# A change to a kernel

A Trainium2 kernel in raw Bass. Each change is traced through the code before it is run; then its result is given, and at the end why.

## The inputs

From the reference program:

~~~python
D_MODEL = 1024
BATCH = 1
SEQ = 512
DEPTH = 1
CHUNK = 64
Q_BLOCK = 128
HEAD_DIM = 64
N_HEADS_SB = 8
N_HEADS_FOX = 8
D_SB = N_HEADS_SB * HEAD_DIM
D_FOX = N_HEADS_FOX * HEAD_DIM
N_BRANCH = 2
IN_SIZES = (D_SB, D_SB, D_SB, D_SB,
            D_FOX, D_FOX, D_FOX, D_FOX,
            N_HEADS_FOX,
            N_BRANCH * D_MODEL)
D_IN = sum(IN_SIZES)
EPS = 1e-6
NEG_BIG = -1e30
N_MEM = 256
MIX_WIDTH = D_MODEL
DA_WIDTH = MIX_WIDTH // 2
CV_WIDTH = MIX_WIDTH - DA_WIDTH
DA_HEADS = 4
DA_VDIM = DA_WIDTH // DA_HEADS
DA_QKDIM = DA_VDIM // 2
ROT_DIM = DA_QKDIM // 4
ROPE_THETA = 500000.0
CV_KERNEL = 31
X_HEADS = 4
X_HEAD_DIM = D_MODEL // X_HEADS
D_FF = 2816
FFN_KERNEL = 3
Q_COLS = DA_HEADS * 2 * DA_QKDIM
K_COLS = DA_HEADS * 2 * DA_QKDIM
V_COLS = DA_HEADS * DA_VDIM
CV_COLS = 2 * CV_WIDTH
IN_COLS = Q_COLS + K_COLS + V_COLS + CV_COLS
_drawn_inputs = setup_inputs
def setup_inputs(seed=0):
    out = dict(first_inputs(seed))
    for name, value in second_inputs(seed + 1).items():
        if name != "x":
            out[name + "_2"] = value
    return out
def setup_inputs(seed=0):
    import zlib
    import numpy as np
    out = dict(_drawn_inputs(seed))
    spreads = {}
    factors = {'norm_g': 5.564,
     'b_gate': 8.0,
     'norm_mix_g_2': 3.1,
     'lam_q1_2': 8.0,
     'lam_k1_2': 2.839,
     'subln_g_2': 5.929,
     'cv_dw_b_2': 3.525,
     'cv_ln_g_2': 6.006,
     'cv_ln_b_2': 6.723,
     'norm_cross_g_2': 8.0,
     'norm_mem_g_2': 8.0,
     'norm_ffn_g_2': 3.988,
     'norm_final_g_2': 2.855}
    for name, (base, spread) in spreads.items():
        noise = np.random.default_rng([zlib.crc32(name.encode()), seed]).standard_normal(out[name].shape)
        drawn = base * np.exp(spread * noise) if base else spread * noise
        out[name] = __import__('jax').numpy.asarray(drawn.astype(out[name].dtype))
    for name, factor in factors.items():
        out[name] = (out[name] * factor).astype(out[name].dtype)
    return out
~~~

## The kernel

This version passes the check below. Parts that the changes do not touch are left out, as marked.

~~~python
from contextlib import ExitStack
import numpy as np
import concourse.bass as bass
from concourse import mybir
F32 = mybir.dt.float32
F32R = mybir.dt.float32r
BF16 = mybir.dt.bfloat16
I32 = mybir.dt.int32
ALU = mybir.AluOpType
ACT = mybir.ActivationFunctionType
AX_X = mybir.AxisListType.X
P = 128
T = 512
D = 1024
KC = 8
M = 256
# ... lines 17 to 19 left out
U = 1024
# ... lines 21 to 24 left out
POFF = {}
_o = 0
for _n, _w in PARAMS:
    POFF[_n] = _o
    _o += _w
NPAR = _o
# ... lines 31 to 75 left out
class Queue:
    def __init__(self, name):
        self.name, self.n, self.items, self.seen, self.sem = name, 0, [], {}, None
    def __call__(self, f, *waits, sig=True):
# ... lines 80 to 84 left out
    def wait(self, *waits):
        for w in waits:
# ... lines 87 to 91 left out
            src, n = w
# ... lines 93 to 95 left out
    def dma(self, line, f, *waits):
        self.wait(*waits)
        line.n += 16
        self.items.append((f, line, 16))
        return (line, line.n)
    def emit(self, eng):
        for f, src, n in self.items:
            if f is None:
                eng.wait_ge(src.sem, n)
            else:
                ins = f(eng)
                if src is not None:
                    ins.then_inc(src.sem, n)
class Line:
    def __init__(self, name):
        self.name, self.n, self.sem = name, 0, None
class Temps:
    def __init__(self, tiles):
        self.tiles, self.i, self.last, self.held = tiles, 0, [None] * len(tiles), set()
    def take(self):
        k = self.i % len(self.tiles)
        self.i += 1
        assert k not in self.held
        self.held.add(k)
        return k, self.tiles[k], self.last[k]
    def give(self, k, *tokens):
        self.last[k] = list(tokens)
        self.held.discard(k)
def build(nc, args, order=None):
    names = []
    plan_only = order is None
    raw_n = 4
    spl_n = 4
    if not plan_only:
        units, par, con, msk, xin, memin, posin, lamin, out = args
# ... lines 131 to 141 left out
    with st:
        RAW = [at(f"raw{i}", [P, U], F32) for i in range(raw_n)]
# ... lines 144 to 152 left out
        par_sb = at("par_sb", [P, NPAR], F32)
        sm = at("sm", [P, 96], F32)
        stat = at("stat", [P, 64], F32)
        nrm = at("nrm", [P, 96], F32)
        sq0 = off[0]
        CV = [at(f"cvt{i}", [P, T], F32, sq0 + 2048 + 4096 * i) for i in range(2)]
        SQh = [at(f"sqh{i}", [P, T], F32R) for i in range(2)]
        SQl = [at(f"sql{i}", [P, T], F32R) for i in range(2)]
        base = off[0]
        X = at("x", [P, KC, T], F32)
# ... lines 163 to 185 left out
        MA = at("ma", [P, U], F32, a1)
# ... lines 187 to 189 left out
        CT = at("ct", [P, T], F32)
        STb = at("stb", [P, T], F32)
        cp0 = off[0]
        CP = at("cp", [P, 4, T + 30], F32)
        ac0 = off[0]
        AC = at("ac", [P, 4, T], F32)
        V2h = at("v2h", [P, 4, T], F32R)
        V2l = at("v2l", [P, 4, T], F32R)
        dq0 = off[0]
        DQh, DQl, DKh, DKl = ([None] * 2 for _ in range(4))
# ... lines 200 to 215 left out
        Oh = at("oh", [P, KC, T], F32R)
        Ol = at("ol", [P, KC, T], F32R)
        MTh = at("mth", [P, KC, M], F32R)
        MTl = at("mtl", [P, KC, M], F32R)
# ... lines 220 to 223 left out
        MRB = at("mrb", [P, M], F32)
        CPh = at("cph", [P, 2, T], F32R)
        CPl = at("cpl", [P, 2, T], F32R)
        MEMT = at("memt", [P, KC, M], F32, ymem)
        off[0] = b2
        NZ = 10
        ZH = at("zh", [P, NZ, T], F32R)
        ZL = at("zl", [P, NZ, T], F32R)
        CB = [at(f"cb{i}", [P, T + 2], F32) for i in range(4)]
        if not plan_only:
            PS = [nc.alloc_psum_tensor(f"ps{i}", [P, T], F32) for i in range(8)]
        pe, act, dve, pool, sp = (Queue(n) for n in ("pe", "act", "dve", "pool", "sp"))
        l_raw = [Line(f"l_raw{i}") for i in range(raw_n)]
        l_mk0, l_mk1, l_x, l_x2, l_mem, l_con, l_par, l_pos, l_lam, l_out = (
            Line(n) for n in ("l_mk0", "l_mk1", "l_x", "l_x2", "l_mem", "l_con", "l_par", "l_pos", "l_lam", "l_out"))
        l_msk = [l_mk0, l_mk1]
        lines = l_raw + l_msk + [l_x, l_x2, l_mem, l_con, l_par, l_pos, l_lam, l_out]
        def con_f(name, w=128):
            o = CONSTS.index(name) * 128
            return con_raw[:, o:o + w]
        def con_r(name):
            o = CONSTS.index(name) * 128
            return conr[:, o:o + 128]
        CO = len(CONSTS) * 128
        def pcol(name, j=0, rows=P):
            return par_sb[0:rows, POFF[name] + j:POFF[name] + j + 1]
        def a_fn(o, i, func, *w, scale=1.0, bias=None, accum=None):
            def f(e):
                k = {} if accum is None else {"accum_out": accum()}
                k["scale"] = scale() if callable(scale) else scale
                if bias is not None:
                    k["bias"] = bias() if callable(bias) else bias
                return e.activation(o(), i(), func, **k)
            return act(f, *w)
        def tt(q, o, a, b, op, *w):
            return q(lambda e: e.tensor_tensor(o(), a(), b(), op), *w)
# ... lines 260 to 262 left out
        def ts(q, o, a, s1, s2, op0, op1, *w):
            def f(e):
                x1 = s1() if callable(s1) else s1
                x2 = s2() if callable(s2) else s2
                if op1 is None:
                    return e.tensor_scalar(o(), a(), x1, None, op0)
                return e.tensor_scalar(o(), a(), x1, x2, op0, op1)
            return q(f, *w)
        def cp(q, o, i, *w):
            return q(lambda e: e.tensor_copy(o(), i()), *w)
        def as32(f):
            return lambda: f().bitcast(F32)
        def split_ps(h, l, src, *w, scale=None):
            if scale is None:
                a = a_fn(h, src, ACT.Copy, *w)
                b = tt(dve, l, src, as32(h), ALU.subtract, a, *w)
            else:
                a = a_fn(h, src, ACT.Copy, *w, scale=scale)
                b = stt(l, src, scale, as32(h), ALU.mult, ALU.subtract, a, *w)
            return a, b
        def split_sb(h, l, src, *w, lo=None):
            a = cp(dve, h, src, *w)
            b = tt(lo or dve, l, src, as32(h), ALU.subtract, a, *w)
            return a, b
        state = {"dma": 0, "split": 0, "use": 0}
        raw_free = [None] * raw_n
# ... lines 289 to 291 left out
        def send(j):
            s = j % raw_n
            raw_tok[j] = sp.dma(l_raw[s], lambda e, s=s, j=j: e.dma_start(RAW[s][:, :], units[j]),
                                raw_free[s])
# ... lines 296 to 342 left out
        def use_raw(name):
            if plan_only:
                names.append(name)
                return 0, None, 0
            j = state["use"]
            assert order[j] == name, (order[j], name)
            state["use"] += 1
            return j % raw_n, raw_tok[j], j
        def used_raw(j, tok):
            if plan_only:
                return
            raw_free[j % raw_n] = [tok]
            pump(j)
            ahead()
        def mm(o, l, r, start, stop, *w, sig=False, skip=False):
            return pe(lambda e: e.matmul(o(), l(), r(), start=start, stop=stop, skip_group_check=skip),
                      *w, sig=sig)
        def mm3(o, lh, ll, rh, rl, first, last, wh=(), wl=(), sig=False):
            mm(o, lh, rh, first, False, *wh)
            mm(o, lh, rl, False, False, *wl)
            return mm(o, ll, rh, False, last, sig=sig)
        bank = [None] * 8
        class Chunk:
            def __init__(self, name, b, rh, rl, n=T, nk=KC, rtok=None, ks=None):
                self.a = (name, b, rh, rl, n, nk, rtok, ks or tuple(range(nk)))
            def half(self, part):
                name, b, rh, rl, n, nk, rtok, order_k = self.a
                if part == 0:
# ... lines 371 to 374 left out
                ks = order_k[:nk // 2] if part == 0 else order_k[nk // 2:]
                tok = None
                for k in ks:
# ... lines 378 to 381 left out
                    mm(o, lh, lambda k=k: rh(k), k == order_k[0], False, ta, rt[0])
                    mm(o, lh, lambda k=k: rl(k), False, False, rt[1])
                    tok = mm(o, ll, lambda k=k: rh(k), False, k == order_k[-1], tb, sig=k == order_k[-1])
                if part == 1:
# ... lines 386 to 388 left out
            def both(self):
                self.half(0)
                return self.half(1)
        h_r = (lambda k: HH[:, k, :], lambda k: HL[:, k, :])
        h_tok = [(None, None)] * KC
        h_read = [None]
# ... lines 395 to 408 stand in the diff
        scr = [tmps]
        t_mk = []
        for g, w in ((0, 512), (1, 256)):
            i, t, _ = tmps.take()
            tm = None
            if not plan_only:
                tm = sp.dma(l_msk[g], lambda e, t=t, g=g: e.dma_start(t[:, :], msk[:, 512 * g:512 * g + 512]))
            t_mk.append(cp(dve, lambda g=g, w=w: MK[:, 512 * g:512 * g + w], lambda t=t, w=w: t[:, 0:w], tm))
            tmps.give(i, t_mk[-1])
        def mask(b, c0, r, which):
            o = lambda: PS[b][:, c0:c0 + 128]
            m0 = 256 if which == "s" else 512
            mm(o, lambda: MK[r:r + 64, 0:128], lambda: MK[r:r + 64, m0:m0 + 128], False, False, *t_mk)
            return mm(o, lambda: MK[r:r + 64, 128:256], lambda: MK[r:r + 64, m0 + 128:m0 + 256], False, True,
                      sig=True)
        def eps():
# ... lines 425 to 522 stand in the diff
                    ALU.mult, ALU.mult, lw, t_gs, t_rb)
            hi = a_fn(lambda k=k: HH[:, k, :], lambda t=t: t[:, :], ACT.Identity, a, t_sh,
                      bias=lambda k=k: sm[:, k:k + 1])
            lo = stt(lambda k=k: HL[:, k, :], lambda t=t: t[:, :], lambda k=k: sm[:, k:k + 1],
                     lambda k=k: HH[:, k, :].bitcast(F32), ALU.add, ALU.subtract, hi)
            tmps.give(i, lo)
            h_tok[k] = (hi, lo)
        x_read = h_tok[KC - 1][1]
        def vproj(name, dh, dl, wfree, scale=None, stok=None):
            toks = []
            for u in range(4):
                s, ta, tb, j = use((name, u))
                for t in range(4):
                    if u == 0:
                        pe.wait(bank[2 + t])
                    for kk in range(2):
                        k = 2 * u + kk
                        o = lambda t=t: PS[2 + t][:, :]
                        wh = lambda s=s, kk=kk: WH[s][:, kk * T:(kk + 1) * T]
                        wl = lambda s=s, kk=kk: WL[s][:, kk * T:(kk + 1) * T]
                        hh = lambda k=k, t=t: HH[:, k, t * 128:(t + 1) * 128]
                        hl = lambda k=k, t=t: HL[:, k, t * 128:(t + 1) * 128]
                        mm(o, hh, wh, k == 0, False, ta, h_tok[k][0])
                        mm(o, hh, wl, False, False, tb)
                        tok = mm(o, hl, wh, False, k == KC - 1, h_tok[k][1], sig=kk == 1)
                    if u == 3:
                        a, b = split_ps(lambda t=t: dh[:, t, :], lambda t=t: dl[:, t, :],
                                        lambda t=t: PS[2 + t][:, :], tok, wfree, stok,
                                        scale=None if scale is None else scale(t))
                        bank[2 + t] = [a, b]
                        toks.append((a, b))
                used(j, tok)
            return toks
# ... lines 556 to 558 left out
        def q_steps(br, c):
# ... lines 560 to 571 left out
            def fin_z():
                m = zc.half(1)
                z_tok[c] = a_fn(lambda: SZ[p][:, :], lambda: PS[0][:, :], ACT.Silu, m, z_free[p])
# ... lines 575 to 601 left out
        def qk_a(h):
            c, r, p = h // 2, 64 * (h % 2), (h // 2) % 2
            later = []
            for i in (3, 2, 1, 0):
# ... lines 606 to 624 left out
                x1 = stt(s1, s2, -16.0, o, ALU.mult, ALU.add, x4, w1)
                x2 = a_fn(s1, s1, ACT.Exp, x1, scale=0.125)
# ... lines 627 to 637 left out
        def mid_a(h):
            for i in (3, 2, 1, 0):
                b, n = 2 + i, T - 128 * i
                for j in range(3, i - 1, -1):
# ... lines 642 to 644 left out
                    mm(o, w, lambda j=j, nj=nj: SPh[:, OFF[j]:OFF[j] + nj], False, False, sp_tok[j][0], bank[b],
                       t_conr, skip=True)
                    m = mm(o, w, lambda j=j, nj=nj: SPl[:, OFF[j]:OFF[j] + nj], False, j == i, sp_tok[j][1],
                           skip=True, sig=j == i)
# ... lines 649 to 675 left out
        def f_steps():
            fc = Chunk(("f", 0), 1, *h_r, rtok=lambda k: h_tok[k])
            def fin():
# ... lines 679 to 686 left out
                x1 = a_fn(s1, s2, ACT.Abs, x0, w1)
                x2 = a_fn(s1, s1, ACT.Exp, x1, scale=-1.0)
# ... lines 689 to 727 left out
        pv_done = m
# ... lines 729 to 732 left out
        def softmax_tile(b, n, scale, t, w, tw):
# ... lines 734 to 737 left out
            x1 = dve(lambda e: e.tensor_reduce(col(cm)(), PS[b][:, 0:n], AX_X, ALU.max, negate=True), w, tw)
            x2 = ts(dve, col(cb), col(cm), scale, None, ALU.mult, None, x1)
# ... lines 740 to 743 left out
        def softmax_sum(x3, cols):
            cs, cr = cols
            return dve(lambda e: e.reciprocal(cr(), cs()), x3), cr
        pt_tok, pt2 = {}, {}
        def turn(b, nj, t, dh, dl, ready, wfree):
            for j in range(nj):
                m = pe(lambda e, j=j: e.transpose(PS[b][:, 128 * j:128 * j + 128], t[:, 128 * j:128 * j + 128],
                                                  con_f("ident")), ready, t_con, bank[b])
            src = lambda: PS[b][:, 0:128 * nj].rearrange("p (j t) -> p j t", j=nj)
            a, l = split_ps(dh, dl, src, m, wfree)
            bank[b] = [a, l]
            return m, a, l
        def sel(h):
            r = 64 * (h % 2)
            return conr[r:r + 40, CO + h:CO + h + 1].to_broadcast([40, 128])
        def qk_b(h):
            c, r, p = h // 2, 64 * (h % 2), (h // 2) % 2
            later = []
            for i in range(4):
# ... lines 763 to 768 left out
                mm(o, lambda: sel(h), lambda n=n: FT[r:r + 40, 0:n], False, False, f_tok[0], t_conr)
                m = mask(b, 128 * i, r, "f")
                k1, t1, w1 = tmps.take()
                x3, cols = softmax_tile(b, n, 0.125, t1, m, w1)
                later.append((i, n, k1, t1, x3, cols))
            for i, n, k1, t1, x3, cols in later:
                x4, rc = softmax_sum(x3, cols)
# ... lines 776 to 779 left out
        def mid_b(h):
            for i in range(4):
# ... lines 782 to 784 left out
                tmps.give(k1, m)
                pt2[i] = (a, l)
        def pv_b(h):
            c = h // 2
            b = 6 + h % 2
            for j in range(4):
                o = lambda j=j: PS[b][:, 128 * j:T]
                lh = lambda j=j: VBh[:, j, c * 128:(c + 1) * 128]
                ll = lambda j=j: VBl[:, j, c * 128:(c + 1) * 128]
                w = [[list(pt2[i]) for i in range(4)], list(vb[j]), bank[b]]
                m = mm3(o, lh, ll, lambda j=j: PTh[:, j, 128 * j:T], lambda j=j: PTl[:, j, 128 * j:T],
                        j == 0, j == 3, wh=w, sig=j == 3)
# ... lines 797 to 814 stand in the diff
            c = h // 2
            if h % 2 == 0:
                steps += q_steps("b", c + 1) if c < 3 else []
            mid_b(h)
            run(steps, 1)
            if h < 7:
                if h % 2 == 1:
                    run(steps, max(0, len(steps) - 2))
                qk_b(h + 1)
            m = pv_b(h)
            t = gate_y(h, m, VAh, VAl, pv_done)
# ... lines 826 to 833 stand in the diff
        def half_unit(name, b0, rh, rl, rtok, n=T):
            s, ta, tb, j = use(name)
            toks = []
            for g in range(2):
                pe.wait(bank[b0 + g])
                for k in range(4):
# ... lines 840 to 842 left out
                    tok = mm3(o, lh, ll, lambda k=k: rh(k), lambda k=k: rl(k), k == 0, k == 3,
                              wh=[ta, rtok(k)[0]], wl=[tb, rtok(k)[1]], sig=k == 3)
# ... lines 845 to 852 left out
        for u in range(4):
            ta = half_unit(("oa", u), 0, lambda k: YAh[:, k, :], lambda k: YAl[:, k, :], lambda k: ya_tok[k])
            tb = half_unit(("ob", u), 2, lambda k: VAh[:, k, :], lambda k: VAl[:, k, :], lambda k: yb_tok[k])
            for g in range(2):
                f = 2 * u + g
                ms = []
                for x in range(2):
# ... lines 860 to 862 left out
                    k1, t1, w1 = tmps.take()
                    sg = a_fn(lambda t1=t1: t1[:, :], lambda b=b: PS[b][:, :], ACT.Sigmoid, tok, w1, t_par,
                              bias=lambda x=x, f=f: pcol("b_gate", 8 * x + f))
                    bank[b] = [sg]
                    yb_, ty = (g, ta[g]) if x == 0 else (2 + g, tb[g])
                    pr = tt(dve, lambda t1=t1: t1[:, :], lambda t1=t1: t1[:, :], lambda yb_=yb_: PS[yb_][:, :],
# ... lines 869 to 872 left out
                s_ = tt(dve, lambda t1=t1: t1[:, :], lambda t1=t1: t1[:, :], lambda t2=t2: t2[:, :], ALU.add,
                        p1, p2)
                hi, lo = split_sb(lambda f=f: mgh(f), lambda f=f: mgl(f), lambda t1=t1: t1[:, :], s_, pv_done,
                                  lo=pool)
                tmps.give(k1, hi, lo)
                tmps.give(k2, s_)
                mg_tok[f] = (hi, lo)
        x_rd = [None] * KC
        x_tok = [None] * KC
        def residual(f, b, tok, gname, gate=None, wx=None, both=False):
            if gate is None:
                x = tt(dve, lambda: X[:, f, :], lambda: PS[b][:, :], lambda: X[:, f, :], ALU.add, tok, wx,
                       x_rd[f])
            else:
                x = stt(lambda: X[:, f, :], lambda: PS[b][:, :], gate, lambda: X[:, f, :], ALU.mult, ALU.add,
                        tok, wx)
            bank[b] = [x]
            if gname:
                g = (lambda: sm[:, 40 + f:41 + f]) if both else (lambda: pcol(gname, f))
                hi = a_fn(lambda: HH[:, f, :], lambda: X[:, f, :], ACT.Copy, x, h_read[0], scale=g)
                lo = stt(lambda: HL[:, f, :], lambda: X[:, f, :], g, lambda: HH[:, f, :].bitcast(F32),
                         ALU.mult, ALU.subtract, hi)
                h_tok[f] = (hi, lo)
            sq, add = square(lambda: X[:, f, :], x)
            x_rd[f] = [sq, hi] if gname else [sq]
            x_tok[f] = x
            if both:
                sq2, add2 = square(lambda: X[:, f, :], x, scale=lambda: pcol("final_g", f))
# ... lines 901 to 907 stand in the diff
            add = None
            chunks = [Chunk((name, f), f % (4 if lead else 2), rh, rl, rtok=rtok, ks=ks) for f in range(KC)]
            for f in range(lead):
                chunks[f].half(0)
            for f in range(KC):
                b = f % (4 if lead else 2)
# ... lines 914 to 918 left out
            warm(ACT.Sqrt)
            return add(7, "o1024", False, True)
        mg_read = (pe, pe.n)
        kp, tp, wp = tmps.take()
        ka, tag, wa = tmps.take()
        kk_, tk, wk = tmps.take()
        kl, tl, wl_ = tmps.take()
        if plan_only:
            t_pos = t_lam = None
        else:
            t_pos = sp.dma(l_pos, lambda e: e.dma_start(tp[:, :].bitcast(I32), posin), wp)
            t_lam = sp.dma(l_lam, lambda e: e.dma_start(tl[:, 0:256], lamin), wl_)
# ... lines 931 to 933 left out
        MAGIC = 12582912.0
        ang, kr, pv_ = lambda: tag[:, :], lambda: tk[:, :], lambda: tp[:, :]
        x0 = cp(dve, ang, lambda: tp[:, :].bitcast(I32), t_pos, wa)
        x1 = ts(dve, ang, ang, lambda: con_raw[:, CO + 8:CO + 9], None, ALU.mult, None, x0, t_con)
        x2 = ts(dve, kr, ang, float(1 / (2 * np.pi)), MAGIC, ALU.mult, ALU.add, x1, wk)
        x3 = ts(dve, kr, kr, MAGIC, None, ALU.subtract, None, x2)
# ... lines 940 to 943 left out
        x8 = a_fn(lambda: STb[:, :], ang, ACT.Sin, x7, mg_read)
        x9 = a_fn(kr, ang, ACT.Abs, x7)
        x10 = ts(dve, kr, kr, -1.0, float(np.pi / 2), ALU.mult, ALU.add, x9)
        x11 = a_fn(lambda: CT[:, :], kr, ACT.Sin, x10, mg_read)
        tmps.give(kp, x0)
        tmps.give(ka, x8, x9)
        tmps.give(kk_, x11)
        x0 = tt(dve, lambda: tl[:, 256:320], lambda: tl[:, 0:64], lambda: tl[:, 64:128], ALU.mult, t_lam)
        x1 = tt(dve, lambda: tl[:, 320:384], lambda: tl[:, 128:192], lambda: tl[:, 192:256], ALU.mult, t_lam)
        x2 = dve(lambda e: e.tensor_reduce(sm[:, 26:28], tl[:, 256:384].rearrange("p (a b) -> p a b", a=2), AX_X,
                                           ALU.add), x0, x1)
        x3 = a_fn(lambda: sm[:, 28:30], lambda: sm[:, 26:28], ACT.Exp, x2)
        x4 = tt(dve, lambda: sm[:, 30:31], lambda: sm[:, 29:30], lambda: sm[:, 28:29], ALU.subtract, x3)
        t_nl = ts(dve, lambda: sm[:, 24:25], lambda: sm[:, 30:31], -LAM_INIT, None, ALU.add, None, x4)
        t_sg = ts(dve, lambda: sm[:, 25:26], lambda: pcol("subln_g_2"), 1.0 - LAM_INIT, None, ALU.mult, None, t_par)
        tmps.give(kl, x2)
        t_fm = tt(dve, lambda: sm[:, 40:48], lambda: par_sb[:, POFF["final_g"]:POFF["final_g"] + 8],
                  lambda: par_sb[:, POFF["norm_mix_g_2"]:POFF["norm_mix_g_2"] + 8], ALU.mult, t_par)
        st_tok = out_proj("wo", mgh, mgl, lambda k: mg_tok[k], "norm_mix_g_2",
# ... lines 963 to 980 stand in the diff
            xf = lambda f=f: X[:, f, :]
            x_new = stt(xf, xf, lambda f=f: pcol("final_g", f), r1, ALU.mult, ALU.mult, t_r1, x_rd[f])
        free1 = st_tok
        t_c2 = tt(dve, lambda: CT[:, :], lambda: CT[:, :], rb, ALU.mult, x11, t_rb)
        t_s2 = tt(dve, lambda: STb[:, :], lambda: STb[:, :], rb, ALU.mult, x8, t_rb)
        t_pad = pool(lambda e: e.memset(CP[:, :, 0:30], 0.0), free1)
        cp_tok = {}
        for j in range(4):
            b0, b1 = ((0, 1), (2, 3), (4, 5), (0, 1))[j]
            ua = hproj(("u", j), b0).both()
            k1, t1, w1 = tmps.take()
            xa = tt(dve, lambda t1=t1: t1[:, :], lambda b0=b0: PS[b0][:, :], rb, ALU.mult, ua, w1, t_rb)
            bank[b0] = [xa]
            ub = hproj(("u", 4 + j), b1).both()
            k2, t2, w2 = tmps.take()
            xb = tt(dve, lambda t2=t2: t2[:, :], lambda b1=b1: PS[b1][:, :], rb, ALU.mult, ub, w2, t_rb)
            bank[b1] = [xb]
            xc = a_fn(lambda t2=t2: t2[:, :], lambda t2=t2: t2[:, :], ACT.Sigmoid, xb)
            xd = tt(dve, lambda j=j: CP[:, j, 30:30 + T], lambda t1=t1: t1[:, :], lambda t2=t2: t2[:, :],
                    ALU.mult, xa, xc, free1)
            tmps.give(k1, xd)
            tmps.give(k2, xd)
            cp_tok[j] = xd
        conv_last = {}
        cv_free_ = [sq_free[1], sq_free[1]]
        conv_steps = []
        def tap(j, x):
            w = lambda: pcol("cv_dw_w_2", 4 * x + j)
            o = lambda: AC[:, j, :]
            i = lambda: CP[:, j, x:x + T]
            if x == 0:
                conv_last[j] = ts(dve, o, i, w, lambda: pcol("cv_dw_b_2", j), ALU.mult, ALU.add, cp_tok[j], t_pad,
                                  free1, t_par)
            else:
                if j < 2:
                    conv_last[j] = stt(o, i, w, o, ALU.mult, ALU.add, conv_last[j])
                else:
                    v = j - 2
                    a = a_fn(lambda: CV[v][:, :], i, ACT.Copy, cv_free_[v], cp_tok[j], t_pad, scale=w)
                    conv_last[j] = tt(pool, o, o, lambda: CV[v][:, :], ALU.add, a, conv_last[j])
                    cv_free_[v] = conv_last[j]
        for j0 in (0, 1):
# ... lines 1023 to 1029 stand in the diff
        def d_steps(h):
            p = h % 2
            out_ = []
            for b, nm, dh, dl, dt in ((0, "dq", DQh, DQl, dq_tok), (1, "dk", DKh, DKl, dk_tok)):
                ch = Chunk((nm, h), b, *h_r, rtok=lambda k: h_tok[k])
                def second(b=b, ch=ch, dh=dh, dl=dl, dt=dt):
                    m = ch.half(1)
                    ps = lambda: PS[b][:, :]
                    hi, lo = split_ps(lambda: RTh[:, :], lambda: RTl[:, :], ps, m, rt_free[0])
                    k1, t1, w1 = tmps.take()
                    x1 = tt(dve, lambda: t1[:, :], ps, lambda: CT[:, :], ALU.mult, m, w1, t_c2)
                    mm(ps, lambda: con_r("rot"), lambda: RTh[:, :], True, False, hi, lo, x1, t_conr)
                    m2 = mm(ps, lambda: con_r("rot"), lambda: RTl[:, :], False, True, lo, sig=True)
                    rt_free[0] = m2
                    k2, t2, w2 = tmps.take()
                    x2 = tt(dve, lambda: t2[:, :], ps, lambda: STb[:, :], ALU.mult, m2, w2, t_s2)
                    bank[b] = [x2]
                    x3 = tt(dve, lambda: t2[:, :], lambda: t2[:, :], lambda: t1[:, :], ALU.add, x2, x1)
                    dt[h] = split_sb(lambda: dh[p][:, :], lambda: dl[p][:, :], lambda: t2[:, :], x3, dq_free[p])
                    tmps.give(k1, x3)
                    tmps.give(k2, dt[h][1])
                out_ += [lambda ch=ch: ch.half(0), second]
            return out_
        at_tok = {}
        at_free = [free1]
        yf_tok = {}
        def qk_d(n_):
# ... lines 1057 to 1059 left out
            for c in range(2):
# ... lines 1061 to 1068 left out
                k1, t1, w1 = tmps.take()
                x3, cols = softmax_tile(b, n, 0.125, t1, m, w1)
                got.append((k1, t1, x3, cols))
# ... lines 1072 to 1076 left out
        def join_d(n_):
# ... lines 1078 to 1083 left out
            x5 = a_fn(n1, n1, ACT.Copy, e1, r1, scale=c1)
            x6 = ts(dve, c2, c2, lambda: sm[:, 24:25], None, ALU.mult, None, r2, t_nl)
            x7 = stt(n2, n2, c2, n1, ALU.mult, ALU.add, x6, x5, e2)
            tmps.give(k1, x7)
            at_tok[n_] = (k2, t2, x7)
        def turn_d(n_):
# ... lines 1090 to 1094 left out
            tmps.give(k2, m)
            at_tok[n_] = (a, l)
        def pv_d(s):
# ... lines 1098 to 1100 left out
            for j in range(js):
                o0 = max(0, 128 * j - 256 * half)
                o = lambda o0=o0: PS[b][:, o0:256]
                w = [list(at_tok[2 * s + 1]), list(at_tok[2 * s]), list(v2[j]), bank[b]]
                m = mm3(o, lambda j=j: V2h[:, j, h * 128:(h + 1) * 128], lambda j=j: V2l[:, j, h * 128:(h + 1) * 128],
                        lambda j=j, o0=o0: ATh[:, j, o0:256], lambda j=j, o0=o0: ATl[:, j, o0:256],
                        j == 0, j == js - 1, wh=w, sig=j == js - 1)
            at_free[0] = m
            x = a_fn(lambda: YF[:, h, 256 * half:256 * half + 256], lambda: PS[b][:, 0:256], ACT.Copy, m, x_new, t_rb)
# ... lines 1110 to 1113 left out
        ln = {}
        def ln_mean(j):
            hi, lo = split_sb(lambda: SQh[0][:, :], lambda: SQl[0][:, :], lambda: AC[:, j, :],
                              conv_last[j], sq_free[0])
            mm(lambda: PS[0][:, :], lambda: con_r("o512"), lambda: SQh[0][:, :], j == 0, False, hi,
               bank[0] if j == 0 else None)
            ln["m"] = sq_free[0] = mm(lambda: PS[0][:, :], lambda: con_r("o512"), lambda: SQl[0][:, :], False, j == 3,
                                      lo, sig=True)
        def ln_diff(j):
            ln[j] = tt(dve, lambda: AC[:, j, :], lambda: PS[0][:, :], lambda: AC[:, j, :], ALU.subtract, ln["m"])
            bank[0] = [ln[j]]
            sq_n[0] = 0
# ... lines 1126 to 1134 stand in the diff
            x1 = stt(s1, lambda: AC[:, j, :], -1.0, lambda: PS[1][:, :], ALU.mult, ALU.mult, ln["s"], ln[j], w1)
            x2 = a_fn(s1, s1, ACT.Silu, x1, t_par, scale=lambda: pcol("cv_ln_g_2", j),
                      bias=lambda: pcol("cv_ln_b_2", j))
            yc_tok[j] = split_sb(lambda: YCh[:, j, :], lambda: YCl[:, j, :], s1, x2, [conv_last[x] for x in range(4)],
                                 lo=pool)
            bank[1] = [x1]
# ... lines 1141 to 1157 stand in the diff
                     t_sg, w1)
            bank[b] = [x1]
            yd_tok[h] = split_sb(lambda: YDh[:, h, :], lambda: YDl[:, h, :], s1, x1, dq_free[0], lo=pool)
            late_t.give(k1, *yd_tok[h])
        for f in d_steps(0):
            f()
            run(conv_steps, 6)
        steps = d_steps(1)
        qk_d(0)
        run(steps, 2)
        qk_d(1)
        join_d(0)
# ... lines 1170 to 1178 stand in the diff
                steps = d_steps(h + 2)
            run(steps, 1)
            run(conv_steps, 3)
            if n < 14:
                qk_d(n + 2)
            if n > 0 and n % 2 == 0:
                pv_d(n // 2 - 1)
# ... lines 1186 to 1188 left out
                join_d(n + 1)
            if n == 15:
                m = pv_d(7)
            if n == 10:
                run(conv_steps, 999)
                sq_free[1] = [sq_free[1], *cv_free_]
                scr[0] = late_t
# ... lines 1196 to 1202 stand in the diff
        run(late, 99)
        scr[0] = tmps
        h_read[0] = (pe, pe.n)
        st_tok = out_proj("wo2", lambda k: YDh[:, k, :] if k < 4 else YCh[:, k - 4, :],
                          lambda k: YDl[:, k, :] if k < 4 else YCl[:, k - 4, :],
                          lambda k: yd_tok[k] if k < 4 else yc_tok[k - 4], "norm_cross_g_2",
                          ks=(4, 5, 6, 7, 0, 1, 2, 3), lead=4)
        a, t_rb = root(rb, 7, st_tok)
        free2 = st_tok
        mem_tok = {}
        t_mem = None
        if not plan_only:
            t_mem = sp.dma(l_mem, lambda e: e.dma_start(MEMT[:, :, :], memin), free2)
        for k in range(KC):
            _, add = square(lambda k=k: MEMT[:, k, :], t_mem, n=M)
            s_ = add(6, "o1024", k == 0, k == KC - 1)
        a, r_ = root(lambda: MRB[:, :], 6, s_, n=M)
        m_tok = [None] * KC
        for k in range(KC):
            k1, t1, w1 = tmps.take()
            s1 = lambda t1=t1: t1[:, 0:M]
            x1 = stt(s1, lambda k=k: MEMT[:, k, :], lambda k=k: pcol("norm_mem_g_2", k), lambda: MRB[:, :],
                     ALU.mult, ALU.mult, r_, w1)
            m_tok[k] = split_sb(lambda k=k: MTh[:, k, :], lambda k=k: MTl[:, k, :], s1, x1, free2)
            tmps.give(k1, m_tok[k][1])
        mem_read = x1
# ... lines 1229 to 1232 left out
        def c_steps(h):
            p = h % 2
            out_ = []
            for g in range(2):
# ... lines 1237 to 1243 left out
                out_ += [lambda ch=ch: ch.half(0), fin]
# ... lines 1245 to 1281 left out
        def qk_c(h):
            p = h % 2
            later = []
            for i in range(4):
# ... lines 1286 to 1293 left out
                x3, cols = softmax_tile(b, M, 1.0 / 16, t1, m, w1)
# ... lines 1295 to 1340 left out
        st_tok = out_proj("co", lambda k: Oh[:, k, :], lambda k: Ol[:, k, :], lambda k: o_tok[k], "norm_ffn_g_2")
# ... lines 1342 to 1347 left out
        def conv3(f, b):
# ... lines 1349 to 1351 left out
            x1 = tt(dve, lambda: CB[q][:, 2:2 + T], lambda: PS[b][:, :], rb, ALU.mult, tok, t_rb, cb_free[q], free3)
# ... lines 1353 to 1355 left out
            x2 = a_fn(s1, lambda: CB[q][:, 2:2 + T], ACT.Copy, x1, w1, scale=lambda: pcol("ffn_dw_w_2", 88 + f))
# ... lines 1357 to 1361 left out
        def up(n):
            s = n % NZ
            k1, t1, x1 = conv3(n, 2 * (n % 2))
            g = a_fn(lambda: t1[:, :], lambda: t1[:, :], ACT.Silu, x1)
            k2, t2, x2 = conv3(22 + n, 2 * (n % 2) + 1)
# ... lines 1367 to 1399 left out
        st_tok = down(2, True)
# ... lines 1401 to 1408 left out
        sp.wait(t_out)
# ... lines 1410 to 1421 left out
def pack_units(order, w):
    def cols(a, c0, n=128, k0=0, nk=8):
        blk = a[128 * k0:128 * (k0 + nk), c0:c0 + n]
        if blk.shape[1] < n:
            blk = np.concatenate([blk, np.zeros((blk.shape[0], n - blk.shape[1]), blk.dtype)], axis=1)
        return blk.reshape(nk, 128, n).transpose(1, 0, 2).reshape(128, nk * n)
# ... lines 1428 to 1486 left out
def kernel(**inputs):
# ... lines 1488 to 1503 left out
    args = [nc.dram_tensor(n, a.shape, mybir.dt.from_np(a.dtype), kind="ExternalInput").ap()
            for n, a in arrays.items()]
    args.append(nc.dram_tensor("out", (D, T), F32, kind="ExternalOutput").ap())
# ... lines 1507 to 1509 left out
~~~

## The check

Each version is built for the chip and then run in the instruction-level simulator with its race detector on. The run must end, and the outputs must be finite and agree with the reference within bounds. A version can fail by a data race, a semaphore race, a deadlock, NaN or inf, wrong values, a read of memory that it has not written, or a refusal by the build. The simulator fills memory that was never written with NaN and refuses most reads of bytes that still belong to an earlier tile.

## Change 1, to the kernel above

~~~diff
--- before.py
+++ after.py
@@ -395,14 +395,17 @@
         def hproj(name, b, **kw):
             return Chunk(name, b, *h_r, rtok=lambda k: h_tok[k], **kw)
         if not plan_only:
+            t_par = sp.dma(l_par, lambda e: e.dma_start(par_sb[:, :], par))
+            t_x = [sp.dma(l_x, lambda e: e.dma_start(X[:, 0:4, :], xin[:, 0:4, :])), None]
+            send(0)
+            t_x[1] = sp.dma(l_x, lambda e: e.dma_start(X[:, 4:8, :], xin[:, 4:8, :]))
             t_con = sp.dma(l_con, lambda e: e.dma_start(con_raw[:, :], con))
-            t_par = sp.dma(l_par, lambda e: e.dma_start(par_sb[:, :], par))
-            t_x = sp.dma(l_x, lambda e: e.dma_start(X[:, :, :], xin))
-            for j in range(raw_n):
+            for j in range(1, raw_n):
                 send(j)
             state["dma"] = raw_n
         else:
-            t_con = t_par = t_x = None
+            t_con = t_par = None
+            t_x = [None, None]
         t_conr = cp(dve, lambda: conr[:, :], lambda: con_raw[:, :], t_con)
         tmps = Temps(TM)
         late_t = Temps(RT if not plan_only else [None] * 2)
@@ -425,98 +428,99 @@
             return con_raw[:, CO + 9:CO + 10]
         sq_n = [0]
         sq_free = [None, None]
-        def square(src, *w, n=T, scale=1.0):
+        def square(src, *w, n=T, scale=1.0, q=None):
             ring = scr[0]
             i, t, lw = ring.take()
             p = sq_n[0] % 2
             sq_n[0] += 1
             a = a_fn(lambda: t[:, 0:n], src, ACT.Square, lw, *w, scale=scale)
-            h = cp(dve, lambda: SQh[p][:, 0:n], lambda: t[:, 0:n], a, sq_free[p])
-            l = tt(dve, lambda: SQl[p][:, 0:n], lambda: t[:, 0:n], lambda: SQh[p][:, 0:n].bitcast(F32),
+            if q is None:
+                h = cp(dve, lambda: SQh[p][:, 0:n], lambda: t[:, 0:n], a, sq_free[p])
+            else:
+                h = a_fn(lambda: SQh[p][:, 0:n], lambda: t[:, 0:n], ACT.Copy, a, sq_free[p])
+            l = tt(q or dve, lambda: SQl[p][:, 0:n], lambda: t[:, 0:n], lambda: SQh[p][:, 0:n].bitcast(F32),
                    ALU.subtract, h, sq_free[p])
             ring.give(i, l)
-            def add(b, ones, first, last, o=0):
-                m = n // 128
-                w = lambda: con_r(ones)[:, 0:2]
-                for t_ in range(m):
-                    mm(lambda t_=t_: PS[b][:, o + 2 * t_:o + 2 * t_ + 2],
-                       lambda t_=t_: SQh[p][:, 128 * t_:128 * t_ + 128], w, first and t_ == 0, False, h, t_conr,
-                       bank[b] if first else None, skip=True)
-                for t_ in range(m):
-                    tok = mm(lambda t_=t_: PS[b][:, o + 2 * t_:o + 2 * t_ + 2],
-                             lambda t_=t_: SQl[p][:, 128 * t_:128 * t_ + 128], w, False, last, l, skip=True,
-                             sig=t_ == m - 1)
+            def add(b, ones, first, last):
+                out_ = lambda: PS[b][:, 0:n]
+                mm(out_, lambda: con_r(ones), lambda: SQh[p][:, 0:n], first, False, h, t_conr,
+                   bank[b] if first else None)
+                tok = mm(out_, lambda: con_r(ones), lambda: SQl[p][:, 0:n], False, last, l, sig=True)
                 sq_free[p] = tok
                 return tok
             return a, add
         nrm_n = [0]
         def warm(func):
             a_fn(lambda: sm[:, 60:61], lambda: con_raw[:, 0:1], func, t_con, (act, act.n))
-        def root_cols(b, *w, n=8, o=0):
-            k = 32 * (nrm_n[0] % 3)
+        def root_cols(b, *w, n=T, raw=False):
+            k = 8 * (nrm_n[0] % 8)
             nrm_n[0] += 1
-            c = lambda: nrm[:, k:k + n]
-            a = a_fn(c, lambda: PS[b][:, o:o + n], ACT.Sqrt, *w, bias=eps)
-            return a, dve(lambda e: e.reciprocal(c(), c()), a), c
-        def spread(b, cols, o, *w, n=T):
+            m = n // 128
+            ring = scr[0]
+            i, t, lw = ring.take()
+            v = lambda: t[:, 0:n].rearrange("p (m j) -> p m j", m=m)
+            c = lambda: nrm[:, k:k + m]
+            d = dve(lambda e: e.tensor_tensor(
+                v(), PS[b][:, 0:n].rearrange("p (m j) -> p m j", m=m),
+                con_f("ident").unsqueeze(1).to_broadcast([P, m, 128]), ALU.mult), lw, t_con, *w)
+            bank[b] = [d]
+            d = dve(lambda e: e.tensor_reduce(c(), v(), AX_X, ALU.add), d)
+            ring.give(i, d)
+            if raw:
+                return d, c
+            a = a_fn(c, c, ACT.Sqrt, d, bias=eps)
+            return dve(lambda e: e.reciprocal(c(), c()), a), c
+        def spread(b, cols, *w, n=T):
             ring = scr[0]
             i, t, lw = ring.take()
             m = n // 128
             d = dve(lambda e: e.tensor_tensor(
                 t[:, 0:n].rearrange("p (m j) -> p m j", m=m),
                 con_f("ident").unsqueeze(1).to_broadcast([P, m, 128]),
-                cols()[:, o:o + 2 * m].rearrange("p (m j) -> p m j", j=2)[:, :, 0:1].to_broadcast([P, m, 128]),
-                ALU.mult), lw, *w, t_con)
+                cols()[:, 0:m].unsqueeze(2).to_broadcast([P, m, 128]), ALU.mult), lw, *w, t_con)
             tok = mm(lambda: PS[b][:, 0:n], lambda: con_f("one"), lambda: t[:, 0:n], True, True, d, bank[b], sig=True)
             ring.give(i, tok)
             return tok
-        def root(dst, b, *w, n=T, o=0):
-            a, r, c = root_cols(b, *w, n=n // 64, o=o)
-            bank[b] = [a]
-            m = spread(b, c, 0, r, n=n)
+        def root(dst, b, *w, n=T):
+            r, c = root_cols(b, *w, n=n)
+            m = spread(b, c, r, n=n)
             x = cp(dve, dst, lambda: PS[b][:, 0:n], m, *w)
             bank[b] = [x]
             return x, x
-        def mod_pe(part, k, b):
-            r, tr, j = use_raw(("ada", part, k))
-            for f in range(8):
-                m = mm(lambda f=f: PS[b][:, f:f + 1], lambda f=f, r=r: RAW[r][:, f * 128:(f + 1) * 128],
-                       lambda k=k: pcol("c", k), k == 0 and f == 0, k == 7 and f == 7, tr, t_par,
-                       bank[b] if k == 0 else None, skip=True, sig=f == 7)
-            used_raw(j, m)
-            return m
-        def mod_dve(part, k, tok):
+        def mod_step(part, k, tok):
             r, tr, j = use_raw(("ada", part, k))
             if k == 0:
                 tok = ts(dve, lambda: MA[:, :], lambda: RAW[r][:, :], lambda: pcol("c", k), None,
-                         ALU.mult, None, tr, t_par)
+                         ALU.mult, None, tr, t_par, tok)
             else:
                 tok = stt(lambda: MA[:, :], lambda: RAW[r][:, :], lambda: pcol("c", k),
                           lambda: MA[:, :], ALU.mult, ALU.add, tr, tok)
             used_raw(j, tok)
             return tok
-        def mod_end(part, m, b):
+        def mod_end(part, tok, b):
+            for f in range(8):
+                m = mm(lambda f=f: PS[b][:, f:f + 1], lambda f=f: MA[:, f * 128:(f + 1) * 128],
+                       lambda: con_f("one", 1), True, True, tok, t_con, bank[b], sig=True)
             a = tt(dve, lambda: sm[:, part * 8:part * 8 + 8], lambda: PS[b][:, 0:8],
                    lambda: par_sb[:, POFF["b_ada"] + part * 8:POFF["b_ada"] + part * 8 + 8], ALU.add, m, t_par)
             bank[b] = [a]
-            return a
+            return a, m
         for k in range(KC):
-            _, add = square(lambda k=k: X[:, k, :], t_x)
+            _, add = square(lambda k=k: X[:, k, :], t_x[k // 4], q=pool)
             st_tok = add(7, "o1024", k == 0, k == KC - 1)
         RB1 = lambda: SZ[1][:, :]
         tok = None
         for k in range(KC):
-            m1 = mod_pe(1, k, 0)
-            tok = mod_dve(0, k, tok)
+            tok = mod_step(1, k, tok)
+        t_sc, m = mod_end(1, tok, 0)
+        tok = m
+        for k in range(KC):
+            tok = mod_step(0, k, tok)
         a, t_rb = root(RB1, 7, st_tok)
-        t_sc = mod_end(1, m1, 0)
         t_g1 = ts(dve, lambda: sm[:, 8:16], lambda: sm[:, 8:16], 1.0, None, ALU.add, None, t_sc)
         t_gs = tt(dve, lambda: sm[:, 8:16], lambda: sm[:, 8:16],
                   lambda: par_sb[:, POFF["norm_g"]:POFF["norm_g"] + 8], ALU.mult, t_g1, t_par)
-        for f in range(8):
-            m = mm(lambda f=f: PS[1][:, f:f + 1], lambda f=f: MA[:, f * 128:(f + 1) * 128],
-                   lambda: con_f("one", 1), True, True, tok, t_con, bank[1], sig=True)
-        t_sh = mod_end(0, m, 1)
+        t_sh, _ = mod_end(0, tok, 1)
         for k in range(KC):
             i, t, lw = tmps.take()
             a = stt(lambda t=t: t[:, :], lambda k=k: X[:, k, :], lambda k=k: sm[:, 8 + k:9 + k], RB1,
@@ -797,18 +801,7 @@
             pt_free[0] = m
             return m
         yb_tok = {}
-        t_gate = None
-        def gate_step(k, t_gate):
-            r, tr, j = use_raw(("ada", 2, k))
-            for f in range(8):
-                m = mm(lambda f=f: PS[0][:, f:f + 1], lambda f=f: RAW[r][:, f * 128:(f + 1) * 128],
-                       lambda: pcol("c", k), True, True, tr, t_par, bank[0], sig=f == 7)
-            used_raw(j, m)
-            o = lambda: sm[:, 16:24]
-            old = (lambda: par_sb[:, POFF["b_ada"] + 16:POFF["b_ada"] + 24]) if k == 0 else o
-            a = tt(dve, o, lambda: PS[0][:, 0:8], old, ALU.add, m, t_gate)
-            bank[0] = [a]
-            return a
+        gate_tok = pv_done
         qk_b(0)
         steps = []
         for h in range(8):
@@ -826,8 +819,9 @@
             if t:
                 yb_tok[c] = t
             run(steps, 2 if h % 2 == 0 else 9)
-            t_gate = gate_step(h, t_gate)
+            gate_tok = mod_step(2, h, gate_tok)
         pv_done = m
+        t_gate, _ = mod_end(2, gate_tok, 0)
         t_xr = None
         if not plan_only:
             t_xr = sp.dma(l_x2, lambda e: e.dma_start(X[:, :, :], xin), pv_done)
@@ -901,7 +895,7 @@
                 x_rd[f].append(sq2)
                 def adds(b_, ones, first, last):
                     add(b_, ones, first, last)
-                    return add2(b_, ones, False, last, o=8)
+                    return add2(6, ones, first, last)
                 return adds
             return add
         def out_proj(name, rh, rl, rtok, gname, gate=None, wx=None, both=False, ks=None, lead=0):
@@ -963,18 +957,18 @@
                           gate=lambda f: sm[:, 16 + f:17 + f], wx=[t_xr, t_gate, t_fm], both=True)
         rb = lambda: RB[:, :]
         r1 = lambda: YF[:, 0, :]
-        a, x1, c1_ = root_cols(7, st_tok)
-        rc2 = lambda: sm[:, 64:72]
+        x1, c1_ = root_cols(7, st_tok)
+        x2_, c2_ = root_cols(6, st_tok, raw=True)
+        rc2 = lambda: sm[:, 64:68]
         x2 = tt(dve, rc2, c1_, c1_, ALU.mult, x1)
-        x2 = tt(dve, rc2, rc2, lambda: PS[7][:, 8:16], ALU.mult, x2, st_tok)
+        x2 = tt(dve, rc2, rc2, c2_, ALU.mult, x2, x2_)
         x3 = a_fn(rc2, rc2, ACT.Sqrt, x2, bias=eps)
         x3 = dve(lambda e: e.reciprocal(rc2(), rc2()), x3)
         t_rc = tt(dve, rc2, rc2, c1_, ALU.mult, x3)
-        bank[7] = [a, x2]
-        m = spread(7, rc2, 0, t_rc)
+        m = spread(7, rc2, t_rc)
         t_rb = cp(dve, rb, lambda: PS[7][:, :], m)
         bank[7] = [t_rb]
-        m = spread(6, c1_, 0, x1)
+        m = spread(6, c1_, x1)
         t_r1 = cp(dve, r1, lambda: PS[6][:, :], m)
         bank[6] = [t_r1]
         for f in range(KC):
@@ -1023,7 +1017,7 @@
             for x in range(31):
                 for j in (j0, j0 + 2):
                     conv_steps.append(lambda j=j, x=x: tap(j, x))
-        v2 = vproj("dv", V2h, V2l, free1, scale=lambda t: (lambda: sm[:, 64 + 2 * t:65 + 2 * t]), stok=t_rc)
+        v2 = vproj("dv", V2h, V2l, free1, scale=lambda t: (lambda: sm[:, 64 + t:65 + t]), stok=t_rc)
         dq_tok, dk_tok = {}, {}
         dq_free = [free1, free1]
         rt_free = [free1]
@@ -1126,9 +1120,8 @@
             _, add = square(lambda: AC[:, j, :], ln[j])
             ln["v"] = add(1, "o512", j == 0, j == 3)
         def ln_root():
-            a, r_, c_ = root_cols(1, ln["v"])
-            bank[1] = [a]
-            ln["s"] = spread(1, c_, 0, r_)
+            r_, c_ = root_cols(1, ln["v"])
+            ln["s"] = spread(1, c_, r_)
         def ln_out(j):
             k1, t1, w1 = late_t.take()
             s1 = lambda: t1[:, :]
@@ -1141,17 +1134,13 @@
             late_t.give(k1, *yc_tok[j])
         yd_tok = {}
         sub = {}
-        def sub_sum(h, first):
+        def sub_sum(h, b):
             sq_n[0] = 0
             _, add = square(lambda: YF[:, h, :], yf_tok[2 * h], yf_tok[2 * h + 1])
-            sub["s"] = add(0, "o128", first, True, o=8 * h)
-        def sub_root(n, o):
-            a, r_, c_ = root_cols(0, sub["s"], n=n, o=o)
-            bank[0] = [a]
-            sub["c"] = (r_, c_)
-        def sub_out(h, b, o):
-            r_, c_ = sub["c"]
-            m = spread(b, c_, o, r_)
+            sub[h] = root_cols(b, add(b, "o128", True, True))
+        def sub_out(h, b):
+            r_, c_ = sub[h]
+            m = spread(b, c_, r_)
             k1, t1, w1 = late_t.take()
             s1 = lambda: t1[:, :]
             x1 = stt(s1, lambda: YF[:, h, :], lambda: sm[:, 25:26], lambda: PS[b][:, :], ALU.mult, ALU.mult, m,
@@ -1170,9 +1159,8 @@
         late = [lambda: ln_mean(0), lambda: ln_mean(1), lambda: ln_mean(2), lambda: ln_mean(3),
                 lambda: ln_diff(0), lambda: ln_diff(1), lambda: ln_diff(2), lambda: ln_diff(3),
                 ln_root, lambda: ln_out(0), lambda: ln_out(1), lambda: ln_out(2), lambda: ln_out(3),
-                lambda: sub_sum(0, True), lambda: sub_sum(1, False), lambda: sub_sum(2, False),
-                lambda: sub_root(24, 0),
-                lambda: sub_out(0, 0, 0), lambda: sub_out(1, 1, 8), lambda: sub_out(2, 0, 16)]
+                lambda: sub_sum(0, 0), lambda: sub_sum(1, 1), lambda: sub_out(0, 0), lambda: sub_out(1, 1),
+                lambda: sub_sum(2, 0), lambda: sub_out(2, 0)]
         for n in range(16):
             h = n // 4
             if n % 4 == 2 and h < 2:
@@ -1196,7 +1184,7 @@
                 late_t.last = [rt_free[0], rt_free[0]]
             if n > 10:
                 run(late, 4)
-        sub_late = [lambda: sub_sum(3, True), lambda: sub_root(8, 24), lambda: sub_out(3, 4, 0)]
+        sub_late = [lambda: sub_sum(3, 4), lambda: sub_out(3, 4)]
         att_done = m
         for f in sub_late:
             f()
~~~

### Trace

1. The hunks, in order.
 - Preamble: `par` goes first; `X` is loaded by two DMAs on line `l_x` (`X[:, 0:4, :]`, then `X[:, 4:8, :]`), with `send(0)` between them; `con` and `send(1..3)` follow.
 - `square` gains `q`; `add` becomes a 128-column ones matmul over n columns of a bank.
 - `root_cols` takes the diagonal through `ident` into `nrm[:, k:k+m]`, k = 8*(n%8). `spread` and `root` lose their offsets.
 - `mod_pe`/`mod_dve` become `mod_step` on DVE into `MA`; `mod_end` does the PE column sum.
 - The first norm reads `t_x[k // 4]` with `q=pool`; part 1 then part 0 run through `MA`.
 - `gate_step` becomes `mod_step(2, h, gate_tok)` plus `mod_end(2, gate_tok, 0)`.
 - `add2` goes to bank 6; the final root reads banks 7 and 6; `rc2` is `sm[:, 64:68]`; the `vproj` scale is `sm[:, 64+t]`.
 - `ln_root`, `sub_sum`, `sub_out` and the `late` list follow the new `root_cols`.

2. The loads. `dma` does `line.n += 16`, appends `(f, line, 16)` and returns `(line, line.n)`. For `l_x` the first call returns (l_x, 16) and the second (l_x, 32). Between them stands `send(0)`, on `l_raw[0]`, with `raw_free[0]` = None, so no wait is emitted. The second `X` DMA has no waits either. The sp queue therefore issues par, X low, raw 0, X high back to back, and both `l_x` transfers are in flight together.

3. Who waits on `l_x`? `square(lambda k=k: X[:, k, :], t_x[k // 4], q=pool)` at k = 0 puts `eng.wait_ge(l_x, 16)` on ACT before `ACT.Square` of `X[:, 0, :]`; k = 3 has the same token. At k = 4 the token is 32. Is 16 met only by the first DMA? The Trainium skill's DMA page says that a DMA runs on up to 16 engines that finish independently and each adds 1, and that a wait for the first of two in-flight DMAs on one semaphore can pass on the second's early increments. With the low half at, say, 15 of 16 and one engine of the high half done, the value is 16 while a share of `X[:, 0:4, :]` has not landed. For HWDGE with k below 16 the sequencer even posts 16 - k at once; the same arithmetic applies.

4. Does anything order the two? Issue from one sp queue is not an order of completion: the same page says completion is not FIFO per issuing engine. No sp wait on (l_x, 16) stands between them, and the intervening `send(0)` is on another line. The wait for 16 is thus one that different increments can meet, on every schedule of this program. The other lines: `l_par` and `l_con` each have one printed DMA; each `l_raw[s]` gets its second DMA only after `raw_free[s]`, whose consumer had waited for the first. The old code had a single DMA on `l_x`, value 16, and the reload is on `l_x2`. So the hazard is new here.

5. `square` with `q=pool`: ACT writes `SQh[p]` after `a` and `sq_free[p]`; Pool subtracts after h. All operands are SBUF, so legal for GpSimd. The temp is given with l, which waits for h. The `add` matmuls wait h and l, and `sq_free[p] = tok` guards the next use. k = 0 uses p 0, k = 1 p 1, k = 2 p 0 waits for k = 0's last matmul. Closed.

6. `add` and `root_cols`: all rows of `PS[b][:, 0:n]` hold the column sum, and `ident` selects column 128m+p for partition p; reduction over j gives [P, m]. For n = 512, m = 4; for M = 256, m = 2. `nrm` k peaks at 56, +4 = 60, under 96. The DVE product has one PSUM input and one SBUF input, legal. `bank[b] = [d]` is set before `spread` starts its matmul with `bank[b]` as a wait; in `root` the copy waits m. The accumulation group closes with `last` before the read. Closed.

7. `mod_step(1, 0, None)`: `ts` writes `MA`, and k = 1..7 chain through tok. `mod_end(1, tok, 0)` runs eight one-column matmuls; each signals, m is the last one's token, and PE completes in order by the Trainium skill's TensorE page. `tok = m` then holds back `mod_step(0, 0, m)`, whose `ts` now includes `tok`, so `MA` is not overwritten early. Each column group has first and last in one matmul, so clearing the bits of its neighbours loses no data. Part 0 ends with `mod_end(0, tok, 0)`, waiting for `bank[0]` = the earlier add.

8. Gate: `gate_tok = pv_done` is the token of the previous phase, so the first `MA` write waits for it; h = 0..7 give k = 0..7. The address `a1` that `MA` shares lies in omitted lines. `mod_end(2, gate_tok, 0)` takes bank 0 after `bank[0]`; `t_gate` is in `wx` of the output projection. The `X` reload waits `pv_done` and touches neither `MA` by name nor bank 0.

9. `add2(6, ones, first, last)`: `adds` issues bank 7 first, then bank 6, and returns the second token. PE order makes it cover both. Both `root_cols` take `st_tok`; `x2` waits x1, then x2_ for `c2_`. `rc2` covers 64..67, and `vproj` reads 64 + t for t = 0..3, as written. `spread(6, c1_, x1)` waits `bank[6]`, the raw diagonal read. Values agree.

10. `sub_sum(h, b)` stores (r_, c_); in `late`, 0 and 1 take banks 0 and 1 and two different `nrm` slots before their `sub_out`. `square` with p = 0 waits `sq_free[0]`. `sub_sum(2, 0)` follows `sub_out(0, 0)`, whose reader is in `bank[0]`. `late_t` has two tiles, and each take is given before the next pair. No fault appears here.

11. Weighing: the arithmetic and bank handling hold in the printed lines. The one fault is structural and is met first, at ACT's first `wait_ge(l_x, 16)`, with two unordered DMAs feeding that semaphore. A detector should name it as a semaphore race before any value is compared; a data race on `X[:, 0:4, :]` is the same fact seen from memory and ranks second.

Verdict before the run: it fails with a semaphore race (chance of passing: 4 in 100).

### Result

The version failed with a semaphore race.

~~~text
SemaphoreRace: Activation (I-7139) waits for semaphore $111 l_x >= 16, which can be met by SP (I-12945) (incremented it to 16) and also by SP (I-12947) (incremented it to 32): on hardware the wait may pass after either.
~~~

## Trying a fix

Steps 2 to 4 of the trace found it. I-12945 and I-12947 are the two `X` loads on `l_x`, raising it to 16 and 32; I-7139 is the ACT wait of `t_x[0]`. A repair must keep the second load's increments off that semaphore; a separate line does so without delaying `send(0)`.

~~~diff
--- before.py
+++ after.py
@@ -235,8 +235,9 @@
         pe, act, dve, pool, sp = (Queue(n) for n in ("pe", "act", "dve", "pool", "sp"))
         l_raw = [Line(f"l_raw{i}") for i in range(raw_n)]
-        l_mk0, l_mk1, l_x, l_x2, l_mem, l_con, l_par, l_pos, l_lam, l_out = (
-            Line(n) for n in ("l_mk0", "l_mk1", "l_x", "l_x2", "l_mem", "l_con", "l_par", "l_pos", "l_lam", "l_out"))
+        l_mk0, l_mk1, l_x, l_xh, l_x2, l_mem, l_con, l_par, l_pos, l_lam, l_out = (
+            Line(n) for n in ("l_mk0", "l_mk1", "l_x", "l_xh", "l_x2", "l_mem", "l_con", "l_par", "l_pos", "l_lam",
+                              "l_out"))
         l_msk = [l_mk0, l_mk1]
-        lines = l_raw + l_msk + [l_x, l_x2, l_mem, l_con, l_par, l_pos, l_lam, l_out]
+        lines = l_raw + l_msk + [l_x, l_xh, l_x2, l_mem, l_con, l_par, l_pos, l_lam, l_out]
         def con_f(name, w=128):
             o = CONSTS.index(name) * 128
@@ -399,5 +400,5 @@
             t_x = [sp.dma(l_x, lambda e: e.dma_start(X[:, 0:4, :], xin[:, 0:4, :])), None]
             send(0)
-            t_x[1] = sp.dma(l_x, lambda e: e.dma_start(X[:, 4:8, :], xin[:, 4:8, :]))
+            t_x[1] = sp.dma(l_xh, lambda e: e.dma_start(X[:, 4:8, :], xin[:, 4:8, :]))
             t_con = sp.dma(l_con, lambda e: e.dma_start(con_raw[:, :], con))
             for j in range(1, raw_n):
~~~

Each half now has its own semaphore, and each wait for 16 needs every increment of its one DMA; k = 4 to 7 wait on `l_xh`. The cost is one more semaphore, likely allocated from `lines` in a left-out part. The main remaining risk is a second fault hidden by the first: `MA` is now written during the later gate steps, and its neighbours at `a1` are not printed. The other printed lines look sound. Chance of passing: 80 in 100.

The patched version passed the check.

The run confirms that a line for each half of `X` removes the race and that nothing printed or left out fails behind it in this check; it was not run on a chip. The patch cures the fault: each wait now counts one DMA's increments. No wait is added, so both loads may still be in flight together, and the split of `X` is kept. It costs one semaphore. The text before the run says that a repair must keep the second load's increments off that semaphore, which is stricter than needed: a wait on sp for (l_x, 16) before the second load, or a wait for 32 at every reader of `X`, would also remove the race, the first by keeping the loads from overlapping and the second by making every reader wait for both halves. The guess that `lines` feeds its allocation fits the pass, though no printed line shows it. The other hunks were not tested alone.

## Why change 1 failed

The message names the two increments, and the Trainium skill's DMA page gives the mechanism. A wait for at least a count is safe when each increment that it does not count is ordered after the wait, or after the increments that it counts. The second load's increments were ordered after neither. Before the change, one DMA on `l_x` filled all of `X`, so 16 could come from nothing else; the reload was already on `l_x2`.

A chip could be harmed too: the same page reports stale reads on trn2 from two in-flight DMAs sharing a semaphore. For this kernel on a chip, not run.

The trace in hindsight. Steps 2 to 4 decided it, and they hold: two tokens on one line, no wait between the DMAs, a consumer of the lower token, and issue order rightly refused as an answer. The remark in step 4 on reuse of `l_raw[s]` rests partly on left-out lines of the pump. Step 7 is wrong about part 0: the diff has `mod_end(0, tok, 1)`, which uses bank 1 and passes `bank[1]`, still None there, so no wait is emitted for it, not bank 0 and the earlier add. This has no bearing on the race. Step 8 left open where `MA` lies, since `a1` is not printed. The patched version keeps the `mod_step`, `root_cols`, bank 6 and `late` changes, so the check found no fault in them together in the simulator; on a chip, not run. The data race that step 11 ranks second is this same fault seen from memory, and the patched version lacks it.

To carry over. When one load is split into several DMAs, check whether a consumer waits for an intermediate value of a semaphore that a later DMA, already allowed in flight, also increments.
